# A change to a kernel

A Trainium2 kernel in raw Bass. Each change is traced through the code before it is run; then its result is given, and at the end why.

## The inputs

From the reference program:

~~~python
D_MODEL = 1024
BATCH = 1
SEQ = 128
DEPTH = 1
DEC_BATCH = 1
DEC_SEQ = 256
PAST_LEN = 128
GRID_W = 64
EPS = 1e-6
GLA_HEADS = 4
GLA_DK = 64
GLA_DV = 128
GLA_GATE_RANK = 16
GLA_GATE_NORM = 16.0
GLA_CHUNK = 32
GLA_KEY_W = GLA_HEADS * GLA_DK
GLA_VAL_W = GLA_HEADS * GLA_DV
MLA_HEADS = 4
Q_LORA = 256
KV_LORA = 128
NOPE_DIM = 64
ROPE_DIM = 32
V_DIM = 128
QK_DIM = NOPE_DIM + ROPE_DIM
MLA_OUT_W = MLA_HEADS * V_DIM
ROPE_THETA = 10000.0
ATTN_BLOCK = 128
MIX_W = GLA_VAL_W + MLA_OUT_W
IN_WIDTHS = (GLA_KEY_W, GLA_KEY_W, GLA_VAL_W, GLA_VAL_W, GLA_GATE_RANK, GLA_GATE_RANK, Q_LORA, KV_LORA, ROPE_DIM)
D_IN = sum(IN_WIDTHS)
N_EXPERTS = 64
TOP_K = 8
N_GROUPS = 8
TOPK_GROUPS = 4
D_EXPERT = 256
ROUTED_SCALE = 2.5
MOE_BLOCK = 128
kernel_name = 'hybrid_gla_mla_moe_diffusion_step'
~~~

The reference program's inputs, by name, type and shape:

~~~text
x_prompt: float32 [1, 128, 1024]
x_sample: float32 [1, 256, 1024]
c: float32 [1, 1024]
state_gla_fwd: float32 [1, 1, 4, 64, 128]
state_gla_bwd: float32 [1, 1, 4, 64, 128]
cache_mla_ckv: float32 [1, 1, 128, 128]
cache_mla_krope: float32 [1, 1, 128, 32]
c_ctx: float32 [1024]
w_ada: float32 [1, 1024, 6144]
b_ada: float32 [1, 6144]
g_norm1: float32 [1, 1024]
g_norm2: float32 [1, 1024]
w_in: float32 [1, 1024, 1984]
w_gk_fwd: float32 [1, 16, 256]
b_gk_fwd: float32 [1, 256]
w_gk_bwd: float32 [1, 16, 256]
b_gk_bwd: float32 [1, 256]
g_gla_out: float32 [1, 128]
g_q_lora: float32 [1, 256]
w_uq: float32 [1, 256, 384]
g_kv_lora: float32 [1, 128]
w_ukv: float32 [1, 128, 768]
g_qk_q: float32 [1, 96]
g_qk_k: float32 [1, 96]
w_out: float32 [1, 1024, 1024]
w_router: float32 [1, 1024, 64]
b_router: float32 [1, 64]
w_exp_gate: float32 [1, 64, 1024, 256]
w_exp_up: float32 [1, 64, 1024, 256]
w_exp_down: float32 [1, 64, 256, 1024]
w_sh_gate: float32 [1, 1024, 256]
w_sh_up: float32 [1, 1024, 256]
w_sh_down: float32 [1, 256, 1024]
~~~

## The kernel

This version passes the check below. Parts that the changes do not touch are left out, as marked.

~~~python
from contextlib import ExitStack
import numpy as np
import concourse.bass as bass
from concourse import mybir
F32 = mybir.dt.float32
F32R = mybir.dt.float32r
BF16 = mybir.dt.bfloat16
I32 = mybir.dt.int32
ALU = mybir.AluOpType
ACT = mybir.ActivationFunctionType
AX = mybir.AxisListType
P = 128
D = 1024
NC = D // P
NT = 3
# ... lines 16 to 18 left out
MH, NOPE, ROPE, VD = 4, 64, 32, 128
QK = NOPE + ROPE
QL, KL = 256, 128
NE, NG, TOPG, TOPK, DE = 64, 8, 4, 8, 256
# ... lines 23 to 27 left out
QTR = 32
QPU = P // QTR
# ... lines 30 to 35 left out
NJOB = NE + NOVER
QMAIN, QOVER = NMAIN * QPU, 2 * NOVER
GCOL = 2 * QPU + 2
def shape_constants():
    i = np.arange(P)
    ident = np.eye(P, dtype=np.float32)
    before = (i[:, None] <= i[None, :]).astype(np.float32)
    after = (i[:, None] >= i[None, :]).astype(np.float32)
# ... lines 44 to 46 left out
    pos = np.arange(2 * P)
    ang = np.stack([(pos // GRID_W)[:, None] * freq, (pos % GRID_W)[:, None] * freq], 1)
# ... lines 49 to 55 left out
    percol = np.arange(P)[:, None]
    minus = np.broadcast_to(-np.arange(NE).astype(np.float32), (P, NE))
    unit, quarter = np.arange(NMAIN)[:, None], np.arange(QPU)[None, :]
# ... lines 59 to 65 left out
    mine = (i[:, None] // QTR == (np.arange(2 * QPU) % QPU)[None, :]).astype(np.float32)
    number = i[:, None] + 1 + P * np.arange(NT)[None, :]
    return np.ascontiguousarray(np.concatenate(
        [ident, before, after, strict, c, s, slot, earlier, np.ones((P, P)), token, mine, number,
         over, percol, minus, rankof, qoff, step, four], 1).astype(np.float32))
CW = {}
_o = 0
for _n, _w in (("ident", P), ("before", P), ("after", P), ("strict", P), ("cos", 2 * ROPE), ("sin", 2 * ROPE),
               ("slot", PAIR), ("earlier", NG * NG), ("ones", P), ("token", TOK), ("mine", 2 * QPU), ("number", NT),
               ("over", NOVER), ("percol", 1), ("minus", NE), ("rankof", QMAIN), ("qoff", QMAIN + QOVER),
# ... lines 76 to 80 left out
LATE = ("token", "mine", "number", "over", "percol", "minus", "rankof", "qoff", "step", "four")
# ... lines 82 to 92 left out
def build(nc, A, O):
    ctx = ExitStack()
    with ctx:
# ... lines 96 to 114 left out
        key = at("key", 58.875, [P, 4, MH, QK])
# ... lines 116 to 195 left out
        names = ("consts_in x_in cols_in w_mla_in w_qk_in w_v_in w_g_in w_u_in cache_in state_in brow_in bank0_zero modrow_zero "
                 "w_out_in silu_ready mod1_sb modT_done xn_ready h_ready xT_done xT_sb proj_done proj_sb "
                 "ada1_used misc_done misc_sb rn_in rn_ln rn_out cqn_ready ckv_ready gate_e gate_l gate_d "
# ... lines 199 to 201 left out
        S = {n: sem(n) for n in names}
# ... lines 203 to 223 left out
        posq = at("posq", 5.5, [P, NT, UNITS * QPU])
        jobs = at("jobs", 9.5, [1, NJOB + 2], I32)
# ... lines 226 to 240 left out
        def lc(n):
            return late[:, LCW[n][0]:LCW[n][0] + LCW[n][1]]
        token, mine, number = lc("token"), lc("mine"), lc("number")
# ... lines 244 to 259 left out
        score, select, weight, picked = (rtile(NT, NE) for _ in range(4))
        top2 = rtile(NT * NG, 8)
        gscore, grank, gmask = rtile(NT, NG), rtile(NT, NG), rtile(NT, NG)
        gcmp, gcmp2 = rtile(NT, NG, NG), rtile(NT, NG, NG)
        top8 = rtile(NT, 8)
        wsum = rtile(NT)
        posp = rtile(NT, NE)
        ncol = rtile(2)
        rank, wide, narrow, cap, excess, ntile, base, end, pcount = (rtile(1) for _ in range(9))
        kcmp, ownm = rtile(NE), rtile(QMAIN)
        cmpc = rtile(TOK // SLOT)
        owner, owner2, offs = rtile(NOVER), rtile(NOVER), rtile(NOVER)
        poT, gaT = rtile(NT, P), rtile(NT, P)
        pcmp = rtile(NOVER // 4)
        slots = sm(4)
        gtok, gslot = slots[:, 0:2], slots[:, 2:4]
        next_slots = sm(4)
        gtmp = sm(2, 2 * QPU)
        maskb = rtb[:, 0:3 * NE].rearrange("p (t e) -> p t e", e=NE)
        strictb, onesb = rtb[:, 3 * NE:3 * NE + P], rtb[:, 3 * NE + P:3 * NE + 2 * P]
        slotsb, countb = rtb[:, 3 * NE + 2 * P:4 * NE + 2 * P], rtb[:, 4 * NE + 2 * P:]
        ss3, v3, r3, t3 = sm(NT), sm(NT), sm(NT), sm(NT)
        names2 = ("x1_in w_router_in shgu_in shd_in late_in x1_out x1_ready sq_done h2_ready "
                 "score_ready mask_ready cnt_sb ownm_ready owner_ready jobs_ready tables_ready sh_sil_ready sh_a_ready "
                 "h2_out row_ready row_taken xt_done next_ready shared_done zeroed tail_in y_ready y_out "
                 "pick_ready gtmp_ready xs_act xs_dve gates_done slots_done place_ready up_done silu_done gated "
                 "turned ast_ready y_done yh_done yl_done scat_done acc_done").split()
        S.update({n: sem(n) for n in names2})
        xg_in = [sem(f"xg_in{k}") for k in range(2)]
        gu_in = [sem(f"gu_in{k}") for k in range(2)]
        dn_in = [sem(f"dn_in{k}") for k in range(2)]
        block = ctx.enter_context(nc.Block())
        lat = [(0, 0), (1, 1), (1, 2)]
        misc = (["lrT"] + [f"z{k}" for k in range(4)] + ["ckvT", "cqT0", "cqT1"]
                + [f"kv{t}{n}" for t in range(4) for n in range(2)] + [f"qm{t}" for t in range(NT)]
                + [f"keyT{h}" for h in range(MH)] + [f"qryT{h}" for h in range(MH)]
# ... lines 296 to 302 stand in the diff
        proj_no = {n: k for k, n in enumerate(proj)}
        wo = [f"wo{t}{n}" for t in range(NT) for n in range(2)] + [f"sg{t}" for t in range(NT)]
        wo_no = {n: k for k, n in enumerate(wo)}
        hr = [f"{n}{t}{x}" for t in range(NT) for n, x in (("h", 0), ("h", 1), ("r", ""))] \
            + [f"{n}{t}{x}" for t in range(NT) for n, x in (("sa", ""), ("sd", 0), ("sd", 1))]
        hr_no = {n: k for k, n in enumerate(hr)}
        NADA = 16
        def mbank(n, w=512):
            return ps[:, 5 + misc_no[n] % 3, 0:w]
        def pbank(n, w=512):
            return ps[:, proj_no[n] % 4, 0:w]
        def wbank(n):
            return ps[:, (4, 2, 3)[wo_no[n] % 3], :]
        def hbank(n, w=512):
            return ps[:, hr_no[n] % 2, 0:w]
        combos = [(0, 0), (1, 0), (0, 1), (1, 2)]
        @block.sync
        def _(sp):
            def load(dst, src, s, n=16):
                sp.dma_start(dst, src).then_inc(S[s], n)
            load(keep[:], A["c_keep"], "consts_in")
            load(x_sb[:, 0, :], A["x_prompt"][0], "x_in")
            load(x_sb[:, 1:3, :], A["x_sample"][0].rearrange("(t p) d -> p t d", p=P), "x_in")
            load(cols[:, 0:44], A["c_cols"], "cols_in")
            w_ada = rows_pc(A["w_ada"][0], 6 * D)
            w_in = A["w_in"][0].rearrange("(c p) n -> p c n", p=P)
            low, high = slice(0, NC // 2), slice(NC // 2, NC)
            for h in range(2):
                for c in range(NC):
                    if h:
                        sp.wait_ge(S["ada1_used"], c + 1)
                    cols_ = w_ada[:, c, 0:2 * D].rearrange("p (j n) -> p j n", j=2)[:, :, h * 512:(h + 1) * 512]
                    sp.dma_start(ada1[:, c], cols_).then_inc(ada1_in[c], 16)
                if not h:
                    load(w_mla[:, low], w_in[:, low, 1536:1984], "w_mla_in")
            load(w_qk[:, low], w_in[:, low, 0:512], "w_qk_in")
            load(w_mla[:, high], w_in[:, high, 1536:1984], "w_mla2_in")
            load(w_qk[:, high], w_in[:, high, 0:512], "w_qk2_in")
            load(tconst[:], A["c_trunk"], "consts_in")
            load(rows[:], A["c_rows"].partition_broadcast(P), "consts_in")
            load(wgk[:], A["c_wgk"], "consts_in")
            load(krope[:, 3, :], A["cache_mla_krope"][0, 0], "cache_in")
            load(ckvn[:, 3, :], A["cache_mla_ckv"][0, 0], "cache_in")
# ... lines 346 to 383 left out
            sp.wait_ge(S["misc_sb"], misc_no["U1"] + 1)
            for d, name in ((0, "new_fwd"), (1, "new_bwd")):
                sp.dma_start(O[name][0, 0].rearrange("(b h) k v -> (h k) b v", h=2), state1[:, d]).then_inc(S["out_done"], 16)
            sp.wait_ge(S["misc_done"], misc_no["pv2"] + 1)
            sp.dma_start(x1[:, 1:3, :], A["x_sample"][0].rearrange("(t p) d -> p t d", p=P)).then_inc(S["x1_in"], 16)
            sp.wait_ge(S["misc_done"], misc_no["o2"] + 1)
# ... lines 390 to 405 left out
            def experts_of(unit):
                return [sp.value_load(jobs[0:1, bass.ds(unit * 2 + j, 1)] if not isinstance(unit, int)
                                      else jobs[0:1, unit * 2 + j:unit * 2 + j + 1], min_val=0, max_val=NE - 1) for j in range(2)]
# ... lines 409 to 417 left out
            sp.wait_ge(S["jobs_ready"], 1)
# ... lines 419 to 427 left out
            n_pairs = sp.value_load(jobs[0:1, NJOB:NJOB + 1], min_val=NMAIN // 2, max_val=NUNIT // 2)
# ... lines 429 to 448 left out
        def _(pe):
            def mm(out, l, r, first, last):
                return nc.tensor.matmul(out, l, r, start=first, stop=last)
            def open_misc(n):
                k = misc_no[n]
                if k >= 3:
                    pe.wait_ge(S["misc_sb"], k - 2)
                return mbank(n)
# ... lines 457 to 462 left out
            def ada(n=1):
                for _ in range(n):
# ... lines 465 to 471 left out
                    for n in range(4):
                        last = mm(ps[32 * n:32 * n + 2, 4, :], silu_c[:, c, :], ada2[k % 2][:, n * 512:(n + 1) * 512], c == 0, c == NC - 1)
# ... lines 474 to 477 left out
            def ada1_piece(h, c):
                pe.wait_ge(ada1_in[c], 16 * (h + 1))
                for j in range(2):
                    for q in range(2):
                        r = 32 * (2 * j + q)
                        last = mm(ps[r:r + 2, 4 * h, 0:256], silu_c[:, c, :], ada1[:, c, j, q * 256:(q + 1) * 256], c == 0, c == NC - 1)
                last.then_inc(S["ada1_used"], 1)
            def mod_t(h):
# ... lines 486 to 488 left out
                for k in range(4):
                    rows_ = ident[0:98, 32 * (k // 2):32 * (k // 2) + 66].rearrange("p (j s) -> p j s", s=2)[:, 0::32, :]
                    last = mm(ps[:, 5, 16 * h + 4 * k:16 * h + 4 * k + 4], mod1[0:98, h, k % 2 * P:(k % 2 + 1) * P], rows_, True, True)
                last.then_inc(S["modT_done"], 1)
            def token_rows(n, t, w, cs=range(NC)):
                o = (open_proj(n) if cs[0] == 0 else pbank(n))[:, 0:w.shape[2]]
                for c in cs:
                    if n == "mla0":
                        pe.wait_ge(S["h_ready"], c + 1)
                    last = mm(o, hT[:, c, t * P:(t + 1) * P], w[:, c, :], c == 0, c == NC - 1)
                if cs[-1] == NC - 1:
                    last.then_inc(S["proj_done"], 1)
            def qk_rows(k, cs=range(NC)):
# ... lines 502 to 504 left out
                for c in cs:
                    last = mm(o, w_qk[:, c, k * P:(k + 1) * P], hT[:, c, :], c == 0, c == NC - 1)
# ... lines 507 to 541 left out
            for k in range(4):
                qk_rows(k, second if k == 0 else range(NC))
                if k == 0:
                    pe.wait_ge(S["lr_sb"], NT)
                    o = open_misc("lrT")
                    for t in range(NT):
                        last = nc.tensor.transpose(o[0:32, t * P:(t + 1) * P], lrM[:, t, :], ident)
                    last.then_inc(S["misc_done"], 1)
                ada()
                if k == 1:
                    pe.wait_ge(S["misc_sb"], misc_no["lrT"] + 1)
                    pe.wait_ge(S["consts_in"], 64)
                    for g in range(4):
                        o = open_misc(f"z{g}")
                        mm(o[:, 0:TOK], wgk[:, g // 2, g % 2, :], lrT[:], True, True).then_inc(S["misc_done"], 1)
                    pe.wait_ge(S["ckv_ready"], 1)
                    pe.wait_ge(S["cache_in"], 32)
                    o = open_misc("ckvT")
                    for t in range(4):
                        last = nc.tensor.transpose(o[:, t * P:(t + 1) * P], ckvn[:, t, :], ident)
                    last.then_inc(S["misc_done"], 1)
                    pe.wait_ge(S["cqn_ready"], 1)
                    for c in range(2):
                        o = open_misc(f"cqT{c}")
                        for t in range(NT):
                            last = nc.tensor.transpose(o[:, t * P:(t + 1) * P], mla[:, t, c:QL:2], ident)
                        last.then_inc(S["misc_done"], 1)
# ... lines 569 to 573 left out
            pe.wait_ge(S["misc_sb"], misc_no["ckvT"] + 1)
            for t in range(4):
                for n in range(2):
                    o = open_misc(f"kv{t}{n}")
                    mm(o[:, 0:384], ckvnT[:, t * P:(t + 1) * P], w_ukv[:, n * 384:(n + 1) * 384], True, True)\
                        .then_inc(S["misc_done"], 1)
            pe.wait_ge(S["misc_sb"], misc_no["cqT1"] + 1)
            for t in range(NT):
                o = open_misc(f"qm{t}")
                for c in range(2):
                    last = mm(o[:, 0:MH * QK], cqT[:, c, t * P:(t + 1) * P], w_uq[:, c, :], c == 0, c == 1)
                last.then_inc(S["misc_done"], 1)
# ... lines 586 to 594 left out
            for h in range(MH):
                o = open_misc(f"keyT{h}")
                for t in range(4):
                    last = nc.tensor.transpose(o[0:QK, t * P:(t + 1) * P], key[:, t, h, :], ident)
                last.then_inc(S["misc_done"], 1)
            pe.wait_ge(S["qry_ready"], 1)
            for h in range(MH):
                o = open_misc(f"qryT{h}")
                for t in range(NT):
                    last = nc.tensor.transpose(o[0:QK, t * P:(t + 1) * P], qry[:, t, h, :], ident)
                last.then_inc(S["misc_done"], 1)
# ... lines 606 to 608 left out
            pe.wait_ge(S["misc_sb"], misc_no["qryT3"] + 1)
            o = open_proj("s0")
            for h in range(MH):
                last = mm(o[:, h * P:(h + 1) * P], qryT[:, h, 0:P], keyT[:, h, 0:P], True, True)
            last.then_inc(S["proj_done"], 1)
            def scores(t):
                for h in range(MH):
                    o = open_proj(f"s{t}{h}")
                    mm(o[:, 0:TOK], qryT[:, h, t * P:(t + 1) * P], keyT[:, h, P:], True, True).then_inc(S["proj_done"], 1)
            def gla_scores(t):
                o = [open_misc(f"A{t}{par}") for par in range(2)]
                last = [None, None]
                for hh in range(2):
                    for d in range(2):
                        for par in range(2):
                            r = slice(par * GDK, (par + 1) * GDK)
                            last[par] = mm(o[par][:, (hh * 2 + d) * P:(hh * 2 + d + 1) * P],
                                           decay_m[r, d * 2 + hh, t * P:(t + 1) * P],
                                           decay_p[r, d * 2 + hh, t * P:(t + 1) * P], True, True)
                for par in range(2):
                    last[par].then_inc(S["misc_done"], 1)
            def gla_out(t):
                pe.wait_ge(S["misc_sb"], misc_no[f"A{t}1"] + 1)
                if t:
                    pe.wait_ge(S["smp_ready"], 2)
                o = open_misc(f"o{t}")
                for h in range(GH):
                    oh = o[:, h * GDV:(h + 1) * GDV]
                    for d in range(2):
                        last = mm(oh, attn[:, h % 2, h // 2, d, :], v_sb[:, t, h * GDV:(h + 1) * GDV], d == 0, not t and d == 1)
                    if t:
                        for d in range(2):
                            last = mm(oh, decay_p[:, d * 2 + h // 2, t * P:(t + 1) * P], stateP[:, t - 1, d, h, :], False, d == 1)
                last.then_inc(S["misc_done"], 1)
            def prob_t(t):
                for h in range(MH):
                    o = open_misc(f"p{t}T{h}")
# ... lines 646 to 648 left out
                    last.then_inc(S["misc_done"], 1)
            def prob_v(t):
                pe.wait_ge(S["misc_sb"], misc_no[f"p{t}T3"] + 1)
                o = open_misc(f"pv{t}")
                for h in range(MH):
                    for k in range(NT):
                        last = mm(o[:, h * VD:(h + 1) * VD], probT[:, h, k, :], val[:, 1 + k, h, :], k == 0, k == NT - 1)
                last.then_inc(S["misc_done"], 1)
# ... lines 657 to 660 left out
            for n in range(2):
                o = open_misc(f"kendT{n}")
                for m in range(4):
                    last = nc.tensor.transpose(o[:, m * P:(m + 1) * P], kend[:, 2 * n + m // 2, m % 2, :], ident)
                last.then_inc(S["misc_done"], 1)
            pe.wait_ge(S["misc_sb"], misc_no["kendT1"] + 1)
            pe.wait_ge(S["proj_sb"], proj_no["v2"] + 1)
            for n in range(2):
                o = open_misc(f"U{n}")
                for m in range(2):
                    k = 2 * n + m
                    for h in range(GH):
                        r = h % 2 * GDK
                        last = mm(o[r:r + GDK, (m * 2 + h // 2) * GDV:(m * 2 + h // 2 + 1) * GDV],
                                  kendT[:, k, h // 2, r:r + GDK], v_sb[:, combos[k][1], h * GDV:(h + 1) * GDV], True, True)
                last.then_inc(S["misc_done"], 1)
            pe.wait_ge(S["prob_ready"], 4)
            o = open_misc("p0T")
            for h in range(MH):
                last = nc.tensor.transpose(o[:, h * P:(h + 1) * P], prob0[:, h, :], ident)
            last.then_inc(S["misc_done"], 1)
# ... lines 682 to 684 left out
            pe.wait_ge(S["misc_sb"], misc_no["p0T"] + 1)
            o = open_misc("pv0")
            for h in range(MH):
                last = mm(o[:, h * VD:(h + 1) * VD], prob0T[:, h, :], val[:, 0, h, :], True, True)
            last.then_inc(S["misc_done"], 1)
            def mixed_t(t):
                pe.wait_ge(S["mix_done"], t + 1)
                for n in range(2):
                    o = open_misc(f"mT{t}{n}")
                    for c in range(4):
                        last = nc.tensor.transpose(o[:, c * P:(c + 1) * P], mixed[:, t, 4 * n + c::NC], ident)
                    last.then_inc(S["misc_done"], 1)
            def out_half(t, n, cs=range(NC)):
                k = wo_no[f"wo{t}{n}"]
                if cs[0] == 0:
                    pe.wait_ge(S["misc_sb"], misc_no[f"mT{t}1"] + 1)
# ... lines 701 to 707 left out
                for c in cs:
                    last = mm(o, mixedT[:, c, t % 2 * P:(t % 2 + 1) * P], w_out[:, c, n * 512:(n + 1) * 512], c == 0, c == NC - 1)
# ... lines 710 to 725 left out
            def router(t):
# ... lines 727 to 729 left out
                for c in range(NC):
                    last = mm(o, h2T[:, c, t * P:(t + 1) * P], w_router[:, c, :], c == 0, c == NC - 1)
                last.then_inc(S["hr_done"], 1)
            def shared_up(t, cs=range(NC)):
                if cs[0] == 0:
                    pe.wait_ge(S["shgu_in"], 32)
                    pe.wait_ge(S["wo_sb"], wo_no[f"sg{t}"] - 2)
                o = wbank(f"sg{t}")
                for c in cs:
                    last = mm(o, h2T[:, c, t * P:(t + 1) * P], w_shgu[:, :, c, :], c == 0, c == NC - 1)
                if cs[-1] == NC - 1:
                    last.then_inc(S["wo_done"], 1)
            def shared_turn(t):
                pe.wait_ge(S["sh_a_ready"], t + 1)
                o = open_hr(f"sa{t}")
                for f in range(2):
                    last = nc.tensor.transpose(o[:, f * P:(f + 1) * P], sh_a[t][:, f::2], ident)
                last.then_inc(S["hr_done"], 1)
            def shared_down(t):
                pe.wait_ge(S["shd_in"], 16)
                pe.wait_ge(S["hr_sb"], hr_no[f"sa{t}"] + 1)
                for n in range(2):
                    o = open_hr(f"sd{t}{n}")
                    for f in range(2):
                        last = mm(o, sh_aT[t][:, f, :], w_shd[:, f, n * 512:(n + 1) * 512], f == 0, f == 1)
                    last.then_inc(S["hr_done"], 1)
# ... lines 756 to 764 left out
            prob_v(2)
            mixed_t(1)
            gla_out(2)
            out_half(1, 0)
            mixed_t(2)
            out_half(1, 1, range(5))
            h2_t(0)
            out_half(1, 1, range(5, NC))
            router(0)
            out_half(2, 0, range(5))
            h2_t(1)
            out_half(2, 0, range(5, NC))
            out_half(2, 1, range(2))
            router(1)
            out_half(2, 1, range(2, NC))
            shared_up(0)
            h2_t(2)
            router(2)
            shared_up(1)
            def gate_slots(first):
                for k in range(2):
                    for t in range(NT):
                        g = gmov[:, t, first + k, :] if isinstance(first, int) else gmov[:, t, bass.ds(first + k, 1), :].rearrange("p a b -> p (a b)")
                        last = mm(ps[:, 3, PAIR + k * GCOL:PAIR + (k + 1) * GCOL], pick[:, t, k * P:(k + 1) * P], g, t == 0, t == NT - 1)
                last.then_inc(S["gates_done"], 1)
            pe.wait_ge(S["mask_ready"], 1)
            pe.wait_ge(S["late_in"], 16)
            o = open_misc("pos")
            for t in range(NT):
                for b in range(t + 1):
                    last = mm(o[:, t * NE:(t + 1) * NE], strictb if b == t else onesb, maskb[:, b, :], b == 0, b == t)
            last.then_inc(S["misc_done"], 1)
            o = open_misc("key")
            for t in range(NT):
                mm(o[0:NE, 0:NE], slotsb, maskb[:, t, :], t == 0, False)
            mm(o[0:NE, 0:NE], ones[0:1, 0:NE], lc("minus")[0:1], False, True)
# ... lines 801 to 819 stand in the diff
                for t in range(NT):
                    last = mm(o[:, t * QMAIN:(t + 1) * QMAIN], z[0:NE, t, :], ownm[0:NE], True, True)
                last.then_inc(S["misc_done"], 1)
# ... lines 823 to 834 stand in the diff
            mm(o[0:1, NOVER:NOVER + 1], ntile[0:NE], ones[0:NE, 0:1], True, True).then_inc(S["misc_done"], 1)
            halves = owner[0:NE].unsqueeze(2).to_broadcast([NE, NOVER, 2])
            o = open_misc("overJ")
            for t in range(NT):
                w = o[:, t * QOVER:(t + 1) * QOVER].rearrange("p (j h) -> p j h", h=2)
                mm(w, poT[0:NE, t, :], halves, True, False)
                last = mm(w, ones[0:NE], offs[0:NE].unsqueeze(2).to_broadcast([NE, NOVER, 2]), False, True)
            last.then_inc(S["misc_done"], 1)
            o = open_misc("overK")
            for t in range(NT):
                w = o[:, t * QOVER:(t + 1) * QOVER].rearrange("p (j h) -> p j h", h=2)
                last = mm(w, gaT[0:NE, t, :], halves, True, True)
            last.then_inc(S["misc_done"], 1)
            def tokens_t(half, n):
                for c in range(4):
                    last = nc.tensor.transpose(ps[:, 4 + 2 * half + n, c * P:(c + 1) * P], xg[:, half, 4 * n + c::NC], ident)
                last.then_inc(S["xt_done"], 1)
            def columns(wide):
                return ((0, 32, 0), (32, 64, 0), (64, 96, 0 if wide else 1), (96, P, 1))
            def up(p, half, wide):
                u = 2 * p + half
                pe.wait_ge(gu_in[half], 64 * p + 64)
                pe.wait_ge(S["gated"], u + 1)
                for c in range(NC):
                    if c == 0:
                        pe.wait_ge(S["xs_act"], 2 * p + half + 1)
                    if c == 4:
                        pe.wait_ge(S["xs_dve"], 2 * p + half + 1)
                    for a, b, j in columns(wide):
                        last = mm(ps[a:b, 0, :], xs[:, c, half * P + a:half * P + b], raw_gu[half][j][:, :, c, :], c == 0, c == NC - 1)
                last.then_inc(S["up_done"], 1)
            def turn(p, half, more):
                u = 2 * p + half
                pe.wait_ge(S["gated"], u + 2)
                pe.wait_ge(S["ast_ready"], u + 1)
# ... lines 870 to 874 left out
            def down(p, half, wide):
# ... lines 876 to 879 left out
                for n in range(2):
                    for f in range(2):
                        for a, b, j in columns(wide):
                            last = mm(ps[a:b, 1 + n, :], ast[:, f, a:b], raw_dn[half][j][:, f, n * 512:(n + 1) * 512], f == 0, f == 1)
                    last.then_inc(S["y_done"], 1)
            def scatter(p, half, ks):
# ... lines 886 to 889 left out
                for k in ks:
# ... lines 891 to 899 left out
                    for z in range(2):
                        last = mm(ps[:, 4 + (6 * half + k) % 4, :], place[:, 1 - half, t * P:(t + 1) * P],
                                  ys[:, z, n * 512:(n + 1) * 512], z == 0, z == 1)
                    last.then_inc(S["scat_done"], 1)
            shared_down(2)
# ... lines 905 to 907 left out
            pe.wait_ge(S["misc_sb"], len(misc))
            pe.sem_inc(S["turned"], 1)
            pe.sem_inc(S["y_done"], 2)
# ... lines 911 to 915 left out
            n_pairs = pe.value_load(jobs[0:1, NJOB:NJOB + 1], min_val=NMAIN // 2, max_val=NUNIT // 2)
            final = pe.value_load(jobs[0:1, NJOB + 1:NJOB + 2], min_val=NMAIN // 2 - 1, max_val=NUNIT // 2 - 1)
# ... lines 918 to 946 left out
        def _(act):
# ... lines 948 to 958 left out
            def take(n, out, w=512, rowsn=P, scale=None):
                act.wait_ge(S["proj_done"], proj_no[n] + 1)
                i = pbank(n, w)[0:rowsn]
                if scale is None:
                    nc.scalar.copy(out, i).then_inc(S["proj_sb"], 1)
                else:
                    nc.scalar.mul(out, i, scale).then_inc(S["proj_sb"], 1)
# ... lines 966 to 972 left out
            act.sem_inc(S["rn_ln"], 1)
# ... lines 974 to 985 left out
            act.sem_inc(S["rn_ln"], 1)
            root(v2, t2, r2)
            for k in range(2):
                take(f"qk{k}", qkT[:, k, :], TOK, P, GDK ** -0.5)
            act.wait_ge(S["misc_sb"], misc_no["z3"] + 1)
# ... lines 991 to 993 left out
            for k in range(2, 4):
                take(f"qk{k}", qkT[:, k, :], TOK)
# ... lines 996 to 1000 left out
            take("v0", v_sb[:, 0, :])
            root(vk, tk, rk)
            take("v1", v_sb[:, 1, :])
            root(vq, tq, rq)
            take("v2", v_sb[:, 2, :])
# ... lines 1006 to 1015 left out
            act.sem_inc(S["proj_sb"], 1)
            for t in (1, 2):
                if t == 2:
                    act.wait_ge(S["misc_done"], misc_no["p1T3"] + 1)
                for h in range(MH):
# ... lines 1021 to 1025 left out
                    act.sem_inc(S["proj_sb"], 1)
# ... lines 1027 to 1031 left out
                act.wait_ge(S["sq_done"], t + 1)
                root(v3[:, t:t + 1], t3[:, t:t + 1], r3[:, t:t + 1])
            def h2_take(t):
                for n in range(2):
                    act.wait_ge(S["hr_done"], hr_no[f"h{t}{n}"] + 1)
                    nc.scalar.copy(h2T[:, 4 * n:4 * n + 4, t * P:(t + 1) * P],
                                   hbank(f"h{t}{n}").rearrange("p (c j) -> p c j", c=4)).then_inc(S["hr_sb"], 1)
            def scores_take(t):
                act.wait_ge(S["hr_done"], hr_no[f"r{t}"] + 1)
                nc.scalar.activation(score[:, t, :], hbank(f"r{t}", NE), ACT.Exp, scale=-1.0).then_inc(S["score_ready"], 1)
                act.wait_ge(S["score_ready"], t + 1)
                act.sem_inc(S["hr_sb"], 1)
            def shared_silu(t):
                if t:
                    act.wait_ge(S["sh_a_ready"], t)
                act.wait_ge(S["wo_done"], wo_no[f"sg{t}"] + 1)
                nc.scalar.activation(sh_sil[:], wbank(f"sg{t}")[:, 0:DE], ACT.Silu).then_inc(S["sh_sil_ready"], 1)
            def shared_turned(t):
                act.wait_ge(S["hr_done"], hr_no[f"sa{t}"] + 1)
                nc.scalar.copy(sh_aT[t][:].rearrange("p f j -> p (f j)"), hbank(f"sa{t}", 2 * P)).then_inc(S["hr_sb"], 1)
            def shared_out(t):
                act.wait_ge(S["h2_out"], 16 * NT)
                for n in range(2):
                    act.wait_ge(S["hr_done"], hr_no[f"sd{t}{n}"] + 1)
                    nc.scalar.copy(acc[:, t, n * 512:(n + 1) * 512], hbank(f"sd{t}{n}")).then_inc(S["hr_sb"], 1)
            norm2(0)
            h2_take(0)
            norm2(1)
            scores_take(0)
            h2_take(1)
            scores_take(1)
            norm2(2)
            h2_take(2)
            scores_take(2)
            shared_silu(0)
            shared_silu(1)
            shared_turned(0)
            shared_silu(2)
            shared_out(0)
            shared_turned(1)
            shared_out(1)
            shared_turned(2)
            shared_out(2)
            def silu(p, half):
                u = 2 * p + half
                act.wait_ge(S["up_done"], u + 1)
                act.wait_ge(S["gated"], u + 1)
                nc.scalar.activation(sil[:], ps[:, 0, 0:DE], ACT.Silu).then_inc(S["silu_done"], 1)
            def take_turned(p, half):
                u = 2 * p + half
                act.wait_ge(S["turned"], u + 2)
                act.wait_ge(S["y_done"], 2 * u + 2)
                nc.scalar.copy(ast[:].rearrange("p f s -> p (f s)"), ps[:, 3, 0:2 * P]).then_inc(S["ast_ready"], 1)
            def high_y(p, half):
                u = 2 * p + half
                act.wait_ge(S["scat_done"], 6 * u + 6)
                for n in range(2):
                    act.wait_ge(S["y_done"], 2 * u + n + 3)
                    nc.scalar.copy(ys[:, 0, n * 512:(n + 1) * 512], ps[:, 1 + n, :]).then_inc(S["yh_done"], 1)
            def tokens(p, half):
                act.wait_ge(S["xt_done"], 4 * p + 2 * half + 1)
                nc.scalar.copy(xs[:, 0:4, half * P:(half + 1) * P], ps[:, 4 + 2 * half, :].rearrange("p (c s) -> p c s", c=4))\
                    .then_inc(S["xs_act"], 1)
            act.wait_ge(S["shared_done"], 1)
            act.sem_inc(S["ast_ready"], 1)
            act.wait_ge(S["x1_out"], 16 * NT)
            tokens(0, 0)
            tokens(0, 1)
            act.wait_ge(S["zeroed"], 2)
            n_pairs = act.value_load(jobs[0:1, NJOB:NJOB + 1], min_val=NMAIN // 2, max_val=NUNIT // 2)
            final = act.value_load(jobs[0:1, NJOB + 1:NJOB + 2], min_val=NMAIN // 2 - 1, max_val=NUNIT // 2 - 1)
            def pair(p, more):
                silu(p, 0)
                take_turned(p, 0)
                high_y(p, 0)
                silu(p, 1)
                take_turned(p, 1)
                if more:
                    act.wait_ge(S["up_done"], 2 * p + 2)
                    tokens(p + 1, 0)
# ... lines 1112 to 1118 left out
        def _(dve):
# ... lines 1120 to 1133 left out
            def take(n):
                dve.wait_ge(S["misc_done"], misc_no[n] + 1)
                return mbank(n)
            def freed(i):
                i.then_inc(S["misc_sb"], 1)
# ... lines 1139 to 1162 left out
            for h in range(2):
# ... lines 1164 to 1174 left out
                dve.sem_inc(S["mod_cols"], 1)
# ... lines 1176 to 1185 left out
            i = take("lrT")
            freed(V.tensor_copy(lrT[:], i[0:32, 0:TOK]))
# ... lines 1188 to 1198 left out
            for k in range(4):
                i = take(f"z{k}")
                freed(V.tensor_scalar(decay_m[:, k, :], i[:, 0:TOK], gkcol[:, k:k + 1], None, ALU.add))
            i = take("ckvT")
            freed(V.tensor_copy(ckvnT[:], i))
            for c in range(2):
                i = take(f"cqT{c}")
                freed(V.tensor_copy(cqT[:, c, :], i[:, 0:TOK]))
# ... lines 1207 to 1227 left out
            for t in range(4):
                for n in range(2):
                    i = take(f"kv{t}{n}")[:, 0:384].rearrange("p (h w) -> p h w", w=NOPE + VD)
                    V.tensor_copy(key[:, t, 2 * n:2 * n + 2, 0:NOPE], i[:, :, 0:NOPE])
                    freed(V.tensor_copy(val[:, t, 2 * n:2 * n + 2, :], i[:, :, NOPE:]))
            for t in range(NT):
                i = take(f"qm{t}")
                freed(V.tensor_copy(qry[:, t].rearrange("p h w -> p (h w)"), i[:, 0:MH * QK]))
# ... lines 1236 to 1266 left out
            qk_norm(key, 4, ssk, vk, tk, rk, row("g_qk_k"), True)
            dve.sem_inc(S["key_ready"], 1)
            qk_norm(qry, NT, ssq, vq, tq, rq, gqs[:], False)
            dve.sem_inc(S["qry_ready"], 1)
# ... lines 1271 to 1288 left out
            for h in range(MH):
                i = take(f"keyT{h}")
                freed(V.tensor_copy(keyT[:, h, :], i[0:QK, :]))
            for h in range(MH):
                i = take(f"qryT{h}")
                freed(V.tensor_copy(qryT[:, h, :], i[0:QK, 0:TOK]))
# ... lines 1295 to 1302 left out
            def gla_masks(t):
                if t:
                    dve.wait_ge(S["misc_done"], misc_no[f"o{t - 1}"] + 1)
                m = tc("before")[:, 0:1]
                for par in range(2):
                    i = take(f"A{t}{par}").rearrange("p (a d j) -> p a d j", a=2, d=2)
                    masks = tconst[:, TCW["before"][0]:TCW["before"][0] + 2 * P].rearrange("p (d j) -> p d j", d=2)
                    freed(V.tensor_tensor(attn[:, par], i, masks.unsqueeze(1).to_broadcast([P, 2, 2, P]), ALU.mult))
            def gla_take(t):
                i = take(f"o{t}")
                freed(V.tensor_copy(mixed[:, t, 0:512], i))
            def prob_take(t):
                if t == 2:
                    dve.wait_ge(S["misc_done"], misc_no["pv1"] + 1)
                for h in range(MH):
                    i = take(f"p{t}T{h}")
                    freed(V.tensor_copy(probT[:, h].rearrange("p k q -> p (k q)"), i[:, 0:TOK]))
            def pv_take(t):
                dve.wait_ge(S["prob_ready"], MH + t * MH)
                own(V.reciprocal(rden[:, t, :], psum_p[:, t, :]))
                i = take(f"pv{t}").rearrange("p (h w) -> p h w", h=MH)
                freed(V.tensor_tensor(mixed[:, t, 512:].rearrange("p (h w) -> p h w", h=MH), i,
                                      rden[:, t, :].unsqueeze(2).to_broadcast([P, MH, VD]), ALU.mult))
            def mix_a(t):
                dve.wait_ge(S["misc_sb"], misc_no[f"o{t}"] + 1)
# ... lines 1328 to 1330 left out
            def mix_b(t):
                root(vo[:, t], to[:, t], ro[:, t])
                dve.wait_ge(S["mix_ready"], t + 1)
                dve.wait_ge(S["misc_sb"], misc_no[f"pv{t}"] + 1)
# ... lines 1335 to 1337 left out
            def mixed_take(t):
                for n in range(2):
                    i = take(f"mT{t}{n}").rearrange("p (c j) -> p c j", c=4)
                    freed(V.tensor_copy(mixedT[:, 4 * n:4 * n + 4, t % 2 * P:(t % 2 + 1) * P], i))
            maxima(1)
            gla_masks(0)
            for n in range(2):
                i = take(f"kendT{n}")
                freed(V.tensor_copy(kendT[:, 2 * n:2 * n + 2].rearrange("p k b j -> p (k b j)"), i))
            for n in range(2):
                i = take(f"U{n}")
                freed(V.tensor_copy(state1[:, 2 * n:2 * n + 2].rearrange("p k b j -> p (k b j)"), i))
            i = take("p0T")
            freed(V.tensor_copy(prob0T[:].rearrange("p h q -> p (h q)"), i))
            gla_take(0)
            prob_take(1)
            dve.wait_ge(S["misc_sb"], misc_no["U1"] + 1)
# ... lines 1355 to 1442 left out
                own(V.tensor_scalar(picked[:, a:b], picked[:, a:b], 1e30, None, ALU.is_ge))
                last = V.tensor_copy(maskb[:, a:b], picked[:, a:b])
                if b == NT:
                    last.then_inc(S["mask_ready"], 1)
                else:
                    own(last)
                own(V.tensor_tensor(weight[:, a:b], score[:, a:b], picked[:, a:b], ALU.mult))
                own(V.tensor_reduce(wsum[:, a:b], weight[:, a:b], AX.X, ALU.add))
                own(V.reciprocal(wsum[:, a:b], wsum[:, a:b]))
                own(V.scalar_tensor_tensor(weight[:, a:b], weight[:, a:b], SCALE_OUT,
                                           wsum[:, a:b].unsqueeze(2).to_broadcast([P, n, NE]), ALU.mult, ALU.mult))
            norm2(1)
            V.tensor_copy(strictb, strict)
            V.tensor_copy(onesb, ones)
            V.tensor_scalar(slotsb, ones[:, 0:NE], float(NE), None, ALU.mult)
            V.memset(countb[:, 0:1], float(NE))
            V.memset(countb[:, 1:2], 1.0)
            route(0, 1)
            residual(2, (0,))
            route(1, 2)
            residual(2, (1,))
            norm2(2)
            dve.wait_ge(S["late_in"], 16)
            route(2, NT)
            def shared_act(t):
                dve.wait_ge(S["sh_sil_ready"], t + 1)
                V.tensor_tensor(sh_a[t][:], wbank(f"sg{t}")[:, DE:], sh_sil[:], ALU.mult).then_inc(S["wo_sb"], 1)
                dve.wait_ge(S["wo_sb"], wo_no[f"sg{t}"] + 1)
                dve.sem_inc(S["sh_a_ready"], 1)
            shared_act(0)
            i = take("pos")
            freed(V.scalar_tensor_tensor(posp, i[:, 0:NT * NE].rearrange("p (t e) -> p t e", t=NT), 1.0, picked, ALU.add, ALU.mult))
            i = take("key")
            own(V.tensor_copy(ncol[0:NE], i[0:NE, NE:NE + 2]))
            freed(V.tensor_scalar(kcmp[0:NE], i[0:NE, 0:NE], ncol[0:NE, 0:1], None, ALU.is_gt))
# ... lines 1478 to 1491 stand in the diff
            own(V.tensor_tensor(excess[0:NE], ncol[0:NE, 1:2], cap[0:NE], ALU.subtract))
            own(V.tensor_scalar(cmpc[0:NE], lc("step")[0:NE], excess[0:NE], None, ALU.is_lt))
            V.tensor_reduce(ntile[0:NE], cmpc[0:NE], AX.X, ALU.add).then_inc(S["cnt_sb"], 1)
            dve.wait_ge(S["cnt_sb"], 1)
            shared_act(1)
            shared_act(2)
            i = take("tabJ")
            off = lc("qoff").unsqueeze(1)
            freed(V.scalar_tensor_tensor(posq[:, :, 0:QMAIN], i[:, 0:NT * QMAIN].rearrange("p (t j) -> p t j", t=NT), -1.0,
                                         off[:, :, 0:QMAIN].to_broadcast([P, NT, QMAIN]), ALU.add, ALU.subtract))
            def gates(i, a, b):
                i = i[:, 0:NT * (b - a) * QPU].rearrange("p (t u j) -> p t u j", t=NT, j=QPU)
                own(V.tensor_copy(gmov[:, :, a:b, 0:QPU], i))
                freed(V.tensor_tensor(gmov[:, :, a:b, QPU:2 * QPU], i, gmov[:].bitcast(F32)[:, :, a:b, 0:QPU], ALU.subtract))
            V.memset(gmov[:, :, 0:NUNIT, 2 * QPU + 1:].bitcast(F32), 0.0)
            V.tensor_copy(gmov[:, :, 0:NUNIT, 2 * QPU:2 * QPU + 1], number.unsqueeze(2).unsqueeze(3).to_broadcast([P, NT, NUNIT, 1]))
            gates(take("tabK"), 0, NMAIN)
            def picks(p):
                cols_ = posq[:, :, bass.ds(p * 2 * QPU, 2 * QPU)] if not isinstance(p, int) else posq[:, :, 0:2 * QPU]
                V.tensor_tensor(pick[:].rearrange("p t (j s) -> p t j s", s=QTR),
                                slotrow.rearrange("p (j s) -> p j s", s=QTR).unsqueeze(1).to_broadcast([P, NT, 2 * QPU, QTR]),
                                cols_.unsqueeze(3).to_broadcast([P, NT, 2 * QPU, QTR]), ALU.is_equal).then_inc(S["pick_ready"], 1)
            def gate_slots(p):
                dve.wait_ge(S["gates_done"], p + 1)
                o = ps[:, 3, PAIR:PAIR + 2 * GCOL].rearrange("p (k g) -> p k g", k=2)
                V.tensor_scalar(slot_row[:].unsqueeze(2), o[:, :, 2 * QPU:2 * QPU + 1], 1.0, 0.0, ALU.subtract, ALU.max).then_inc(S["row_ready"], 1)
                V.tensor_copy(next_slots[:, 0:2].unsqueeze(2), o[:, :, 2 * QPU:2 * QPU + 1])
                V.tensor_tensor(gtmp, o[:, :, 0:2 * QPU], mine.unsqueeze(1).to_broadcast([P, 2, 2 * QPU]), ALU.mult).then_inc(S["gtmp_ready"], 1)
                dve.wait_ge(S["gtmp_ready"], p + 1)
                V.tensor_reduce(next_slots[:, 2:4], gtmp, AX.X, ALU.add).then_inc(S["next_ready"], 1)
            dve.wait_ge(S["misc_sb"], misc_no["tabK"] + 1)
            picks(0)
            gate_slots(0)
            i = take("start")
            freed(V.tensor_copy(base[0:NE], i[0:NE, 0:1]))
            dve.wait_ge(S["misc_sb"], misc_no["start"] + 1)
            ov = lc("over")[0:NE]
# ... lines 1529 to 1534 left out
            i = take("overR")
            own(V.tensor_copy(jobs[0:1, NE:NJOB], i[0:1, 0:NOVER]))
            freed(V.tensor_scalar(pcmp[0:1], lc("four")[0:1], i[0:1, NOVER:NOVER + 1], None, ALU.is_lt))
            dve.wait_ge(S["misc_sb"], misc_no["overR"] + 1)
            own(V.tensor_reduce(pcount[0:1], pcmp[0:1], AX.X, ALU.add))
            own(V.tensor_scalar(jobs[0:1, NJOB:NJOB + 1], pcount[0:1], float(NMAIN // 2), None, ALU.add))
            own(V.tensor_scalar(jobs[0:1, NJOB + 1:NJOB + 2], pcount[0:1], float(NMAIN // 2 - 1), None, ALU.add))
            i = take("overJ")
            V.memset(posq[:, :, QMAIN + QOVER:], -1.0)
            freed(V.scalar_tensor_tensor(posq[:, :, QMAIN:QMAIN + QOVER], i[:, 0:NT * QOVER].rearrange("p (t j) -> p t j", t=NT), -1.0,
                                         off[:, :, QMAIN:].to_broadcast([P, NT, QOVER]), ALU.add, ALU.subtract))
            V.memset(gmov[:, :, NUNIT:, :].bitcast(F32), 0.0)
            gates(take("overK"), NMAIN, NUNIT)
            dve.wait_ge(S["misc_sb"], misc_no["overK"] + 1)
            dve.sem_inc(S["tables_ready"], 1)
            dve.wait_ge(S["misc_sb"], len(misc))
            dve.sem_inc(S["shared_done"], 1)
# ... lines 1552 to 1582 left out
            dve.sem_inc(S["gated"], 1)
            dve.sem_inc(S["yl_done"], 2)
# ... lines 1585 to 1587 left out
            dve.sem_inc(S["place_ready"], 1)
            places(0)
            dve.wait_ge(S["hr_sb"], len(hr))
            n_pairs = dve.value_load(jobs[0:1, NJOB:NJOB + 1], min_val=NMAIN // 2, max_val=NUNIT // 2)
            final = dve.value_load(jobs[0:1, NJOB + 1:NJOB + 2], min_val=NMAIN // 2 - 1, max_val=NUNIT // 2 - 1)
# ... lines 1593 to 1622 left out
        def _(pool):
# ... lines 1624 to 1632 left out
            for t in range(4):
                i = G.tensor_copy(key[:, t, :, NOPE:], krope[:, t, :].unsqueeze(1).to_broadcast([P, MH, ROPE]))
                i.then_inc(S["pool_chain"], 1)
            pool.wait_ge(S["pool_chain"], NT + 4)
            pool.sem_inc(S["krope_ready"], 1)
# ... lines 1638 to 1644 left out
            def gather(p):
                pool.wait_ge(S["row_ready"], p + 1)
                pool.sem_inc(S["row_taken"], 1)
# ... lines 1648 to 1653 left out
            final = pool.value_load(jobs[0:1, NJOB + 1:NJOB + 2], min_val=NMAIN // 2 - 1, max_val=NUNIT // 2 - 1)
# ... lines 1655 to 1692 left out
~~~

## The check

Each version is built for the chip and then run in the instruction-level simulator with its race detector on. The run must end, and the outputs must be finite and agree with the reference within bounds. A version can fail by a data race, a semaphore race, a deadlock, NaN or inf, wrong values, a read of memory that it has not written, or a refusal by the build. The simulator fills memory that was never written with NaN and refuses most reads of bytes that still belong to an earlier tile.

## Change 1, to the kernel above

~~~diff
--- before.py
+++ after.py
@@ -296,7 +296,7 @@
                 + ["A00", "A01", "kendT0", "kendT1", "U0", "U1", "p0T", "o0"] + [f"p1T{h}" for h in range(MH)]
                 + ["A10", "A11", "pv0", "pv1", "o1", "mT00", "mT01"] + [f"p2T{h}" for h in range(MH)]
                 + ["A20", "A21", "pv2", "mT10", "mT11", "o2", "mT20", "mT21"]
-                + ["pos", "key", "tabP", "tabG", "tabR", "tabJ", "tabK", "start", "overR", "overJ", "overK"])
+                + ["pos", "key", "tabR", "tabP", "tabG", "tabJ", "tabK", "start", "overR", "overJ", "overK"])
         misc_no = {n: k for k, n in enumerate(misc)}
         proj = ([f"mla{t}" for t in range(NT)] + [f"qk{k}" for k in range(4)] + [f"v{t}" for t in range(NT)]
                 + [f"g{t}" for t in range(NT)] + ["s0"] + [f"s{t}{h}" for t in (1, 2) for h in range(MH)])
@@ -801,19 +801,19 @@
             for t in range(NT):
                 mm(o[0:NE, NE:NE + 2], maskb[:, t, :], countb, t == 0, False)
             mm(o[0:NE, NE:NE + 2], lc("minus")[0:1], ident[0:1, 0:2], False, True).then_inc(S["misc_done"], 1)
-            shared_up(2, range(NC // 2))
+            shared_up(2, range(2))
+            pe.wait_ge(S["ownm_ready"], 1)
+            o = open_misc("tabR")
+            mm(o[0:1, 0:NE].rearrange("p (u j) -> p u j", j=2), lc("percol")[0:NE],
+               ownm[0:NE].rearrange("e (u q) -> e u q", q=QPU)[:, :, 0::QPU - 1], True, True).then_inc(S["misc_done"], 1)
             pe.wait_ge(S["misc_sb"], misc_no["pos"] + 1)
             for n, z in (("tabP", posp), ("tabG", weight)):
                 o = open_misc(n)
                 for t in range(NT):
                     last = nc.tensor.transpose(o[0:NE, t * P:(t + 1) * P], z[:, t, :], ident)
                 last.then_inc(S["misc_done"], 1)
-            pe.wait_ge(S["ownm_ready"], 1)
-            o = open_misc("tabR")
-            mm(o[0:1, 0:NE].rearrange("p (u j) -> p u j", j=2), lc("percol")[0:NE],
-               ownm[0:NE].rearrange("e (u q) -> e u q", q=QPU)[:, :, 0::QPU - 1], True, True).then_inc(S["misc_done"], 1)
             shared_turn(0)
-            shared_up(2, range(NC // 2, NC))
+            shared_up(2, range(2, NC))
             pe.wait_ge(S["misc_sb"], misc_no["tabG"] + 1)
             for n, z in (("tabJ", poT), ("tabK", gaT)):
                 o = open_misc(n)
@@ -823,12 +823,12 @@
             pe.wait_ge(S["cnt_sb"], 1)
             o = open_misc("start")
             mm(o[0:NE, 0:1], strict[0:NE, 0:NE], ntile[0:NE], True, True).then_inc(S["misc_done"], 1)
+            shared_turn(1)
+            shared_turn(2)
             shared_down(0)
-            shared_turn(1)
-            shared_down(1)
             pe.wait_ge(S["pick_ready"], 1)
             gate_slots(0)
-            shared_turn(2)
+            shared_down(1)
             pe.wait_ge(S["owner_ready"], 1)
             o = open_misc("overR")
             mm(o[0:1, 0:NOVER], lc("percol")[0:NE], owner[0:NE], True, True)
@@ -1478,14 +1478,14 @@
             dve.wait_ge(S["misc_sb"], misc_no["key"] + 1)
             own(V.tensor_reduce(rank[0:NE], kcmp[0:NE], AX.X, ALU.add))
             V.tensor_scalar(ownm[0:NE], lc("rankof")[0:NE], rank[0:NE], None, ALU.is_equal).then_inc(S["ownm_ready"], 1)
+            i = take("tabR")
+            freed(V.tensor_copy(jobs[0:1, 0:NE], i[0:1, 0:NE]))
+            dve.wait_ge(S["misc_sb"], misc_no["tabR"] + 1)
+            dve.sem_inc(S["jobs_ready"], 1)
             i = take("tabP")
             freed(V.tensor_copy(poT[0:NE].rearrange("p t j -> p (t j)"), i[0:NE, 0:TOK]))
             i = take("tabG")
             freed(V.tensor_copy(gaT[0:NE].rearrange("p t j -> p (t j)"), i[0:NE, 0:TOK]))
-            i = take("tabR")
-            freed(V.tensor_copy(jobs[0:1, 0:NE], i[0:1, 0:NE]))
-            dve.wait_ge(S["misc_sb"], misc_no["tabR"] + 1)
-            dve.sem_inc(S["jobs_ready"], 1)
             V.tensor_scalar(wide[0:NE], rank[0:NE], float(WIDE), float(QTR), ALU.is_lt, ALU.mult)
             own(V.tensor_scalar(narrow[0:NE], rank[0:NE], float(NE - WIDE), float(QTR), ALU.is_ge, ALU.mult))
             own(V.scalar_tensor_tensor(cap[0:NE], wide[0:NE], float(SLOT), narrow[0:NE], ALU.add, ALU.subtract))
~~~

### Trace

1. Hunks in order.
 - `misc` list: "tabR" moves ahead of "tabP" and "tabG", which changes `misc_no` and so the banks `5 + misc_no % 3` of those three.
 - PE block: `shared_up(2)` is split at 2 instead of `NC // 2`. The `ownm_ready` wait and the tabR matmul move ahead of the tabP and tabG transposes.
 - PE tail: `shared_turn(1)` and `shared_turn(2)` now precede `shared_down(0)`, and `shared_down(1)` follows `gate_slots(0)`. This touches `hr_done`, `hr_sb`, `sh_a_ready` and PSUM banks 0 and 1.
 - DVE: the tabR take, the copy to `jobs` and the `jobs_ready` increment move ahead of tabP and tabG.
 - The `hr` list and the ScalarE code do not change.

2. Does the misc queue stay consistent? Write pos = n. Then key = n+1, tabR = n+2, tabP = n+3, tabG = n+4, tabJ = n+5. PE issues pos, key, tabR, tabP, tabG, tabJ, and DVE takes them in the same order. `open_misc` waits `misc_sb >= k - 2`: tabR needs n, the count after mT21, and tabP needs n+1, after pos. tabG needs n+2, after key, and tabJ needs n+3, after tabR, which DVE frees before tabP. Numbers and order agree.

3. Can the earlier `pe.wait_ge(S["ownm_ready"], 1)` close a cycle? DVE reaches `ownm` after pos, key and `shared_act(0)`. The first two were issued by PE before the wait. `shared_act(0)` needs `sh_sil_ready >= 1`, and so sg0, issued in `shared_up(0)`, also earlier. Nothing there depends on tabP or on the second part of `shared_up(2)`. It closes.

4. Does the split group for sg2 suffer? `wo_no["sg2"]` is 8, and 8 % 3 = 2 selects bank 3. The matmuls put between its halves write banks 5 to 7 (misc) and 0 or 1 (sa0). The PSUM page of the Trainium skill states that `first_mm` clears bits only in its own bank and quadrants, so c = 0..1 survive until c = 2..7. `wo_done` still rises once, at c = 7.

5. Is `jobs` published with its data? `freed(V.tensor_copy(jobs[0:1, 0:NE], ...))` increments `misc_sb`, and DVE waits `misc_no["tabR"] + 1` = n+3 before `dve.sem_inc(S["jobs_ready"], 1)`. Since tabR is the third take from pos, that count includes the copy itself. The later writes cover `jobs[NE:NJOB]` and the two columns from `NJOB` on, other columns.

6. Now the tail. From the `hr` list, t = 0, 1, 2 give h and r numbers 0 to 8. Then sa0 = 9, sd00 = 10, sd01 = 11, sa1 = 12, sd10 = 13, sd11 = 14, sa2 = 15, sd20 = 16, sd21 = 17. `hbank` uses the number modulo 2. PE now issues sa0, sa1, sa2, sd00, sd01, and so on: does the numbering still hold?

7. Consumers on ScalarE run `shared_turned(0)`, `shared_silu(2)`, `shared_out(0)`, `shared_turned(1)`, `shared_out(1)`. Printed `hr_sb` increments are two per `h2_take`, one per `scores_take`, one per `shared_turned` and two per `shared_out`: 6 + 3 + 3 + 6 = 18, matching `dve.wait_ge(S["hr_sb"], len(hr))`. Before any sd result, `hr_sb` can reach only 6 + 3 + 1 = 10.

8. `shared_turn(1)` first waits `sh_a_ready >= 2`. DVE's `shared_act(1)` follows `cnt_sb`, which needs no later PE work, so this wait is met. Next comes `open_hr("sa1")`. Its body is left out. With two banks, reuse of number 12's bank requires number 10 (sd00) to have been drained, a count of 11, by the same pattern as `open_misc` with its three banks.

9. That count of 11 can come only from `shared_out(0)`, n = 0, which waits `hr_done >= hr_no["sd00"] + 1` = 11. After sa0 `hr_done` is 10, and the eleventh increment is either sa1, blocked behind the open, or sd00, queued behind `shared_turn(1)` in PE's program. PE waits for ScalarE and ScalarE for PE; no other engine increments either semaphore in the printed lines.

10. What if `open_hr` waited for less? Then sa1 would finish first and raise `hr_done` to 11. `shared_out(0)` would read bank 0 as sd00 while it holds the transpose of `sh_a[1]`. Either way the order breaks, but a bank-reuse wait makes the stop come first.

11. Remaining places: `shared_down(0)`'s wait `hr_sb >= 10` would be met, but is never reached; `gate_slots(0)` and overR come after the stop.

12. Weighing: the tabR move and the split are sound. The turn reorder, without a matching change to `hr` or to ScalarE, leaves PE at `open_hr("sa1")` with `hr_sb` at 10 and ScalarE with `hr_done` at 10, on every schedule. The unseen body of `open_hr` is the one reservation. The forecast is a deadlock.

Verdict before the run: it deadlocks (chance of passing: 4 in 100).

### Result

The version deadlocked.

~~~text
DeadlockException: Deadlock detected!
simulate(): machine quiescent with 24 timeline(s) still parked — deadlock:
  core 0 I-1371: parked on SemWait { wait: SyncWait { sync_type: semaphore, id: 162, ant_name: Some("hr_sb"), wait_mode: sem_ge_imm, wait_value: Some(11), wait_reg: None }, receive_overhead_ns: 29 }
  core 0 I-2515: parked on SemWait { wait: SyncWait { sync_type: semaphore, id: 161, ant_name: Some("hr_done"), wait_mode: sem_ge_imm, wait_value: Some(11), wait_reg: None }, receive_overhead_ns: 8 }
  core 0 I-3407: parked on SemWait { wait: SyncWait { sync_type: semaphore, id: 207, ant_name: Some("gates_done"), wait_mode: sem_ge_imm, wait_value: Some(1), wait_reg: None }, receive_overhead_ns: 7 }
[cut]
~~~

## Trying a fix

Steps 8 and 9 found it: the `hr_sb` wait for 11 (I-1371) is PE's `open_hr("sa1")`; the `hr_done` wait for 11 (I-2515) is ScalarE's `shared_out(0)`. `hr` and ScalarE must adopt PE's new order. The third wait, `gates_done`, follows. The message is cut.

~~~diff
--- before.py
+++ after.py
@@ -305,5 +305,5 @@
         wo_no = {n: k for k, n in enumerate(wo)}
         hr = [f"{n}{t}{x}" for t in range(NT) for n, x in (("h", 0), ("h", 1), ("r", ""))] \
-            + [f"{n}{t}{x}" for t in range(NT) for n, x in (("sa", ""), ("sd", 0), ("sd", 1))]
+            + [f"sa{t}" for t in range(NT)] + [f"sd{t}{n}" for t in range(NT) for n in range(2)]
         hr_no = {n: k for k, n in enumerate(hr)}
         NADA = 16
@@ -1068,8 +1068,8 @@
             shared_turned(0)
             shared_silu(2)
+            shared_turned(1)
+            shared_turned(2)
             shared_out(0)
-            shared_turned(1)
             shared_out(1)
-            shared_turned(2)
             shared_out(2)
             def silu(p, half):
~~~

Now sa0 to sa2 are 9 to 11 and the sd results 12 to 17 in all three places. The wait for sa1 becomes 9, already reached; sa2 needs 10, from `shared_turned(0)`. sd00 needs 11 and sd10 needs 13, both supplied in order. The total stays 18. The risk is the left-out placement of `sh_aT`: if its buffers share bytes, the earlier `shared_turned(2)` could race. Separate indices make three buffers likely, so a pass is expected. Chance of passing: 81 in 100.

The patched version passed the check.

The run confirms that one order in `hr`, on PE and on ScalarE removes the stop, and the simulator's race detector found no race from the earlier `shared_turned(2)`; the patched version was not run on a chip. The patch cures the fault and keeps every move of the change. It gives up draining sd00 and sd01 before the second and third turns. The try inferred the wait inside `open_hr`, and three separate `sh_aT` buffers, because the lines that fix them are left out; a pass does not prove either inference.

## Why change 1 failed

The deciding rule comes from the code: the place of a name in `hr` fixes both its bank and the counts that its waits ask for, so numbering, issue on PE and taking on ScalarE have to share one order. In the kernel before the change, `shared_turn` and `shared_down` followed the `hr` order, which protected these lines. A chip would hang too: the page "Debugging Trainium Hangs" of the Trainium skill lists an unsatisfiable set of semaphore waits as a cause of hangs. Not run there.

The trace in hindsight. Steps 7 to 9 decided it, and they hold. Steps 8 and 9 inferred the wait inside `open_hr`, whose body is left out, from the three-bank `open_misc`; the value in the message's `hr_sb` wait supports that inference and eases the doubt kept in step 12. The same value speaks against the weaker wait of step 10. The last words of step 3 can mislead: its own argument shows that the earlier wait closes no cycle. The tabR move and the split of `shared_up(2)`, cleared in steps 2 to 5, are unchanged in the patched version, which passes.

To carry over. When matmul groups that share rotating PSUM banks are reordered on PE, recompute each group's number from the list that fixes bank and semaphore count, and check that the draining engine takes the groups in that same order.
